# A change to a kernel

A Trainium2 kernel in Tile for eight cores. Each change is traced through the code before it is run; then its result is given, and at the end why.

## The inputs

From the reference program:

~~~python
D_MODEL = 1024
BATCH = 1
SEQ = 1024
DEPTH = 1
N_NSA_HEADS = 8
NSA_KV_GROUPS = 2
NSA_HEAD_DIM = 64
CMP_LEN = 32
CMP_STRIDE = 16
CMP_HIDDEN = 256
SLC_BLOCK = 64
SLC_TOP_N = 16
WINDOW = 512
N_MLA_HEADS = 8
MLA_NOPE_DIM = 64
MLA_ROPE_DIM = 32
MLA_V_DIM = 64
MLA_Q_LORA = 256
MLA_KV_LORA = 128
ROPE_THETA = 10000.0
MIX_WIDTH = N_NSA_HEADS * NSA_HEAD_DIM + N_MLA_HEADS * MLA_V_DIM
D_FF = -(-8 * D_MODEL // (3 * 256)) * 256
D_PLE = 256
QBLK = 128
ALPHA = (2 * DEPTH) ** 0.25
BETA = (8 * DEPTH) ** -0.25
LN_EPS = 1e-5
RMS_EPS = 1e-6
NEG_INF = -1e30
FORCE_SCORE = 1e6
NSA_KV_W = NSA_KV_GROUPS * NSA_HEAD_DIM
IN_SPLITS = (N_NSA_HEADS * NSA_HEAD_DIM, NSA_KV_W, NSA_KV_W, NSA_KV_W, NSA_KV_W, NSA_KV_W, NSA_KV_W,
             3 * N_NSA_HEADS, MLA_Q_LORA, MLA_KV_LORA, MLA_ROPE_DIM)
D_IN = sum(IN_SPLITS)
kernel_name = 'hybrid_nsa_mla_deepnorm_block'
_first_inputs = setup_float32
_narrow_inputs = setup_float32
~~~

The reference program's inputs, by name, type and shape, before any split over the cores:

~~~text
x: bfloat16 [1, 1024, 1024]
p: bfloat16 [1, 1, 1024, 256]
w_in: bfloat16 [1, 1024, 1720]
w_ck1: bfloat16 [1, 2048, 256]
w_ck2: bfloat16 [1, 256, 64]
pos_ck: bfloat16 [1, 32, 64]
w_cv1: bfloat16 [1, 2048, 256]
w_cv2: bfloat16 [1, 256, 64]
pos_cv: bfloat16 [1, 32, 64]
mla_q_norm: bfloat16 [1, 256]
w_uq: bfloat16 [1, 256, 768]
mla_kv_norm: bfloat16 [1, 128]
w_ukv: bfloat16 [1, 128, 1024]
w_out: bfloat16 [1, 1024, 1024]
ln1_g: bfloat16 [1, 1024]
ln1_b: bfloat16 [1, 1024]
w_up: bfloat16 [1, 1024, 5632]
w_down: bfloat16 [1, 2816, 1024]
ln2_g: bfloat16 [1, 1024]
ln2_b: bfloat16 [1, 1024]
w_ple_gate: bfloat16 [1, 1024, 1024]
w_ple: bfloat16 [1, 256, 1024]
ln3_g: bfloat16 [1, 1024]
ln3_b: bfloat16 [1, 1024]
~~~

## The kernel

This version passes the check below.

~~~python
import numpy as np
import ml_dtypes
import concourse.bass as bass
import concourse.tile as tile
from concourse import mybir
from concourse.kernels.custom_comms.operand import get_peer_info
from concourse.libnrt import PhysicalAddress
from concourse.replica_groups import logical_to_physical_core_id
BF = mybir.dt.bfloat16
F32 = mybir.dt.float32
FH = mybir.dt.float16
AF = mybir.ActivationFunctionType
ALU = mybir.AluOpType
AX = mybir.AxisListType.X
GROUP = [list(range(8))]
ALPHA = 2.0 ** 0.25
NEG = -1e30
VN_F = 136
VM_F = 66
def input_shard_spec():
    rows = ("core_a", "core_b", "hbm")
    return {"x": (None, rows, None), "p": (None, None, rows, None)}
def _tables():
    bf = ml_dtypes.bfloat16
    T = 1024
    pos = np.arange(T, dtype=np.float32)
    inv = (np.float32(10000.0) ** (-np.arange(16, dtype=np.float32) / np.float32(16))).astype(np.float32)
    ang = pos[:, None] * inv[None, :]
    cos, sin = np.cos(ang), np.sin(ang)
    rope = np.concatenate([cos, cos, -sin, sin], axis=1).astype(np.float32)
    kpos = np.arange(T)
    kaug = np.stack([(kpos // 128) * 128, kpos % 128, np.ones(T)])
    cend = np.arange(64) * 16 + 31
    caug = np.zeros((64, 64), np.float32)
    caug[0] = 1
    caug[1] = (cend // 128) * 128
    caug[2] = cend % 128
    caug[3] = 1
    qaug = np.zeros((8, 3, T), np.float32)
    for h in range(8):
        s = 2.0 ** -(h + 1)
        qaug[h, 0] = s
        qaug[h, 1] = s
        qaug[h, 2] = -s * (kpos // 128) * 128
    q = np.arange(128)
    causal_s = np.where(q[None, :] > q[:, None], NEG, 0.0)
    win_s = np.where(q[None, :] <= q[:, None], NEG, 0.0)
    tt = np.arange(T)
    cm = (cend[None, :] <= tt[:, None]) & (np.arange(64)[None, :] < 63)
    cmp_s = np.where(cm, 0.0, NEG).reshape(8, 128, 64).transpose(1, 0, 2).reshape(128, 512)
    cmp_t = np.where(cm.T, 0.0, NEG)
    hi = np.float32(np.asarray(ALPHA, np.float32).astype(bf))
    lo = np.float32(ALPHA) - hi
    sq = np.concatenate([causal_s, causal_s.T, win_s, win_s.T, cmp_s], axis=1)
    valid = (tt >= 31).astype(np.float32).reshape(8, 128).T
    return dict(
        idt=np.concatenate([np.eye(128), np.eye(128) * hi, np.eye(128) * lo], axis=1).astype(bf),
        rope=rope.astype(np.float16),
        kaug=kaug.astype(bf),
        caug=caug.astype(bf),
        qaug=qaug.reshape(8 * 3, T).astype(bf),
        sq=sq.astype(bf),
        cmpt=cmp_t.astype(bf),
        valid=np.ascontiguousarray(valid),
    )
def mix(tiles, pieces):
    for i, (scores, values) in enumerate(tiles):
        scores()
        for f in pieces[i] if i < len(pieces) else ():
            f()
        if i:
            tiles[i - 1][1]()
    return [tiles[-1][1]]
def kernel(tc, ins, outs):
    nc = tc.nc
    tabs = {k: nc.inline_tensor(np.ascontiguousarray(v), name="tab_" + k) for k, v in _tables().items()}
    dep = mybir.DependencyInfo(mybir.DependencyClass.Sync, mybir.DependencyReason.DATA)
    def after(inst, other):
        tc.add_manual_dep(inst.ins, other.ins.name, dep, reason="order of loads")
    order = tc.manual_schedule(engines={mybir.EngineType.PE, mybir.EngineType.DVE, mybir.EngineType.Activation, mybir.EngineType.SP, mybir.EngineType.Pool})
    order.__enter__()
    x = ins["x"][0]
    w_in = ins["w_in"][0].rearrange("(k p) n -> p k n", p=128)
    w_up = ins["w_up"][0].rearrange("(k p) n -> p k n", p=128)
    w_down = ins["w_down"][0].rearrange("(j p) n -> p j n", p=128)
    w_gate = ins["w_ple_gate"][0].rearrange("(k p) n -> p k n", p=128)
    w_ple = ins["w_ple"][0].rearrange("(k p) n -> p k n", p=128)
    keep = tc.alloc_tile_pool(name="keep", bufs=1)
    ones = keep.tile([128, 1], BF, name="ones")
    bigw = tc.alloc_tile_pool(name="bigw", bufs=1)
    ps = tc.alloc_tile_pool(name="ps", bufs=1, space=bass.MemoryType.PSUM)
    def bank(tag, dt=F32, shape=(128, 512)):
        return ps.tile(list(shape), dt, name=tag, tag=tag, bufs=2)
    xT = keep.tile([128, 8, 128], BF, name="xT")
    xTk = [xT[:, k, :] for k in range(8)]
    ident = keep.tile([128, 3, 128], BF, name="ident")
    MT = keep.tile([128, 8, 128], BF, name="MT")
    mhalf = keep.tile([128, 2], F32, name="mhalf")
    lnr = keep.tile([32, 128], BF, name="lnr")
    lnc = keep.tile([128, 32], F32, name="lnc")
    pr = keep.tile([128, 256], BF, name="pr")
    prT = keep.tile([128, 2, 128], BF, name="prT")
    nc.gpsimd.memset(mhalf[:], -0.5)
    wout = bigw.tile([128, 8, 1024], BF, name="wout", tag="wout")
    chunks = [(j, min(4, 22 - j)) for j in range(0, 22, 4)]
    wup = [bigw.tile([128, 8, 2, 512], BF, name="wup%d" % c, tag="wup%d" % c) for c in range(3)]
    att = tc.alloc_tile_pool(name="att", bufs=1)
    sq = att.tile([128, 512 + 512], BF, name="sq")
    masks = {n: sq[:, 128 * i:128 * (i + 1)] for i, n in enumerate(("cs", "ct", "ws", "wt"))}
    idm = ident[:, 0, :]
    cmps = sq[:, 512:1024].rearrange("p (b c) -> p b c", b=8)
    cmpt = att.tile([64, 1024], BF, name="cmpt")
    valid = att.tile([128, 8], F32, name="valid")
    N3 = att.tile([128, 3, 1024], BF, name="N3")
    C2 = att.tile([128, 2, 528], BF, name="C2")
    VN = att.tile([128, 8, VN_F], BF, name="VN")
    VM = att.tile([128, 8, VM_F], BF, name="VM")
    M2 = att.tile([128, 2, 1024], FH, name="M2")
    KC = att.tile([128, 64], BF, name="KC")
    VC = att.tile([64, 65], BF, name="VC")
    wc1 = att.tile([128, 2, 16, 256], BF, name="wc1")
    wc2 = att.tile([128, 2, 2, 64], BF, name="wc2")
    posr = att.tile([32, 2, 2, 64], BF, name="posr")
    idh = att.tile([128, 128], FH, name="idh")
    wk = tc.alloc_tile_pool(name="wk", bufs=1)
    Am = [wk.tile([128, 4, 128], FH, name="Am%d" % i) for i in range(2)]
    An = [wk.tile([128, 4, 128], BF, name="An%d" % i) for i in range(2)]
    gate = wk.tile([128, 8, 3], F32, name="gate")
    om = wk.tile([128, 8, 128], BF, name="om")
    SO = wk.tile([128, 8, 128], BF, name="SO")
    sel = wk.tile([128, 128], BF, name="sel")
    own = wk.tile([128, 1024], BF, name="own")
    R = wk.tile([128, 2, 2, 4], F32, name="R")
    okay = wk.tile([128, 16], BF, name="okay")
    low = wk.tile([1, 1], F32, name="low")
    flag = wk.tile([1, 1], mybir.dt.int32, name="flag")
    def score(qap, kap, hf, A, col, lo):
        parts = wk.tile([128, 4, 2], F32, name="parts", tag="parts", bufs=2)
        steps = []
        def piece(i, qb, cur, k):
            n = 128 * len(cur)
            s = bank("s")
            mm = []
            if lo and cur[0] == qb - 4:
                mm.append((0, "ws"))
            if cur[-1] == qb:
                mm.append((n - 128, "cs"))
            nc.tensor.matmul(s[:, 0:n], lhsT=qap(qb), rhs=kap(cur[0] * 128, n), start=True, stop=not mm)
            for jx, (o, m) in enumerate(mm):
                nc.tensor.matmul(s[:, o:o + 128], lhsT=idm, rhs=masks[m], start=False, stop=jx == len(mm) - 1)
            if hf:
                nc.vector.tensor_reduce(out=parts[:, i, k:k + 1], in_=s[:, 0:n], axis=AX, op=ALU.max)
            else:
                nc.vector.tensor_reduce(out=A[:, i, col:col + 1], in_=s[:, 0:n], axis=AX, op=ALU.max, negate=True)
        for i in range(4):
            qb = 4 * hf + i
            blocks = list(range(max(0, qb - 4) if lo else 0, qb + 1))
            h = min(4, (len(blocks) + 1) // 2) if hf else 4
            for k, cur in enumerate(c for c in (blocks[:h], blocks[h:]) if c):
                steps.append(lambda i=i, qb=qb, cur=cur, k=k: piece(i, qb, cur, k))
        if hf:
            steps.append(lambda: nc.vector.tensor_reduce(out=A[:, :, col], in_=parts[:], axis=AX, op=ALU.max, negate=True))
        return steps
    def put_max(A, dst, hf):
        dt = A[:].dtype
        p = bank("s", dt, (128, 4, 128))
        for i in range(4):
            nc.tensor.transpose(p[:, i, :], A[:, i, :], idh[:] if dt == FH else idm)
        nc.vector.tensor_copy(out=dst[96:128, 0, hf * 512:(hf + 1) * 512], in_=p[96:128, :, :].rearrange("p a b -> p (a b)"))
    def packs(hf, lo):
        if hf == 0:
            return [[[(0, 0, 4)], [(1, 1, 3), (3, 3, 1)]], [[(2, 2, 2)]]]
        if lo:
            return [[[(3, 4, 4)], [(4, 4, 4)]], [[(2, 4, 3), (0, 4, 1)], [(5, 5, 3), (7, 7, 1)]], [[(1, 4, 2), (6, 6, 2)]]]
        return [[[(0, 4, 4)], [(1, 4, 4)]], [[(2, 4, 4)], [(3, 4, 4)]], [[(4, 4, 4)], [(5, 5, 3), (7, 7, 1)]], [[(6, 6, 2)]]]
    spare = []
    def attend(qap, kap, vap, hf, lo, fin):
        hold = []
        out = []
        def scores(tiles, where):
            st = spare.pop() if spare else bank("st", F32, (128, 1024))
            pT = wk.tile([128, 1024], BF, name="pT", tag="pT", bufs=4)
            for bi, banks in enumerate(tiles):
                off = 512 * bi
                for kb, q0, n in banks:
                    mm = []
                    if q0 == kb:
                        mm.append((0, "ct"))
                    if lo and q0 <= kb + 4 < q0 + n:
                        mm.append(((kb + 4 - q0) * 128, "wt"))
                    nc.tensor.matmul(st[:, off:off + n * 128], lhsT=kap(kb * 128, 128), rhs=qap(q0 * 128, n * 128), start=True, stop=not mm)
                    for jx, (o, m) in enumerate(mm):
                        nc.tensor.matmul(st[:, off + o:off + o + 128], lhsT=idm, rhs=masks[m], start=False, stop=jx == len(mm) - 1)
                    for i in range(n):
                        where.append((kb, q0 + i, pT[:, off + i * 128:off + (i + 1) * 128]))
                    off += n * 128
            nc.scalar.activation(out=pT[:, 0:off], in_=st[:, 0:off], func=AF.Exp)
        def values(where, last):
            first = not hold
            if first:
                hold.append(bank("o", F32, (128, 4, 128)))
            o = hold[0]
            for jx, (kb, q, p) in enumerate(where):
                nc.tensor.matmul(o[:, q - 4 * hf, 0:65], lhsT=p, rhs=vap(kb), start=first and jx == 0, stop=last and jx == len(where) - 1)
            if last:
                fin(o)
        all_ = packs(hf, lo)
        for ti, tiles in enumerate(all_):
            where = []
            out.append((lambda tiles=tiles, where=where: scores(tiles, where),
                        lambda where=where, ti=ti: values(where, ti == len(all_) - 1)))
        return out
    def scale_out(o, hf, g, dst):
        r = wk.tile([128, 4], F32, name="r", tag="r", bufs=4)
        inv = R[:, hf, g - 1, :] if g else r[:]
        nc.vector.reciprocal(out=inv, in_=o[:, :, 64])
        if g is not None:
            nc.vector.tensor_tensor(out=r[:], in0=inv, in1=gate[:, 4 * hf:4 * hf + 4, g], op=ALU.mult)
        nc.vector.tensor_tensor(out=dst, in0=o[:, :, 0:64], in1=r[:].unsqueeze(2).to_broadcast([128, 4, 64]), op=ALU.mult)
    def own_scores(hf, eng=nc.vector):
        h = slice(hf * 512, (hf + 1) * 512)
        for i in range(2):
            eng.tensor_tensor(out=own[64 * i:64 * i + 64, h], in0=N3[0:64, 0, h], in1=N3[0:64, 1 + i, h], op=ALU.mult)
    def shift_rows(hf):
        s = bank("s")
        h = slice(hf * 512, (hf + 1) * 512)
        nc.tensor.matmul(s[:], lhsT=sel[:], rhs=own[:, h], start=True, stop=True)
        (nc.scalar.copy if hf else nc.vector.tensor_copy)(out=N3[96:98, 0, h], in_=s[96:98, :])
    def max_rows(hf, r, n):
        s = bank("s", BF, (128, 4, 128))
        h = slice(hf * 512, (hf + 1) * 512)
        for i in range(4):
            nc.tensor.transpose(s[:, i, :], An[hf][:, i, :], idm)
        nc.vector.tensor_copy(out=N3[r:r + n, 0, h], in_=s[r:r + n, :, :].rearrange("p a b -> p (a b)"))
    def check():
        nc.vector.tensor_scalar(out=okay[:], in0=R[:].rearrange("p a b c -> p (a b c)"), scalar1=1e-30, scalar2=None, op0=ALU.is_ge)
        s = bank("s")
        nc.tensor.matmul(s[0:1, 0:16], lhsT=ones[:], rhs=okay[:], start=True, stop=True)
        nc.vector.tensor_reduce(out=low[:], in_=s[0:1, 0:16], axis=AX, op=ALU.min)
        nc.vector.tensor_scalar(out=flag[:], in0=low[:], scalar1=127.5, scalar2=None, op0=ALU.is_lt)
    def s_mla(hf):
        return score(lambda qb: M2[:, 0, qb * 128:(qb + 1) * 128], lambda c, n: M2[:, 1, c:c + n], hf, Am[hf], 96, False)
    def t_mla(hf):
        return attend(lambda c, n: M2[:, 0, c:c + n], lambda c, n: M2[:, 1, c:c + n], lambda kb: VM[:, kb, 0:65], hf, False,
                      lambda o: scale_out(o, hf, None, om[:, 4 * hf:4 * hf + 4, 64:128]))
    qb_ = lambda qb: N3[:, 0, qb * 128:(qb + 1) * 128]
    def s_slc(hf):
        return score(qb_, lambda c, n: N3[:, 1, c:c + n], hf, An[hf], 96, False)
    def s_win(hf):
        return score(qb_, lambda c, n: N3[:, 2, c:c + n], hf, An[hf], 97, True)
    def s_cmp(hf):
        s = bank("s")
        for i in range(4):
            qb = 4 * hf + i
            nc.tensor.matmul(s[:, i * 64:(i + 1) * 64], lhsT=qb_(qb), rhs=KC[:], start=True, stop=False)
            nc.tensor.matmul(s[:, i * 64:(i + 1) * 64], lhsT=idm, rhs=cmps[:, qb, :], start=False, stop=True)
        nc.vector.tensor_reduce(out=An[hf][:, :, 64], in_=s[:, 0:256].rearrange("p (a b) -> p a b", a=4), axis=AX, op=ALU.max, negate=True)
    qt = lambda c, n: N3[:, 0, c:c + n]
    ot = [[wk.tile([128, 4, 64], F32, name="ot%d%d" % (hf, i)) for i in range(3)] for hf in range(2)]
    def t_slc(hf):
        return attend(qt, lambda c, n: N3[:, 1, c:c + n], lambda kb: VN[:, kb, 0:65], hf, False,
                      lambda o: scale_out(o, hf, 1, ot[hf][1][:]))
    def t_cmp(hf):
        hold = []
        def scores():
            st = spare.pop() if spare else bank("st", F32, (128, 1024))
            nc.tensor.matmul(st[0:64, 0:512], lhsT=KC[:], rhs=qt(hf * 512, 512), start=True, stop=False)
            nc.tensor.matmul(st[0:64, 0:512], lhsT=idm[0:64, 0:64], rhs=cmpt[:, hf * 512:(hf + 1) * 512], start=False, stop=True)
            pT = wk.tile([64, 512], BF, name="pTc", tag="pTc", bufs=2)
            hold.append(pT)
            nc.scalar.activation(out=pT[:], in_=st[0:64, 0:512], func=AF.Exp)
        def values():
            o = bank("s", F32, (128, 4, 128))
            for i in range(4):
                nc.tensor.matmul(o[:, i, 0:65], lhsT=hold[0][:, i * 128:(i + 1) * 128], rhs=VC[:], start=True, stop=True)
            r = wk.tile([128, 4], F32, name="r", tag="r", bufs=4)
            nc.vector.reciprocal(out=r[:], in_=o[:, :, 64])
            nc.vector.tensor_tensor(out=r[:], in0=r[:], in1=gate[:, 4 * hf:4 * hf + 4, 0], op=ALU.mult)
            nc.vector.tensor_tensor(out=ot[hf][0][:], in0=o[:, :, 0:64], in1=r[:].unsqueeze(2).to_broadcast([128, 4, 64]), op=ALU.mult)
            nc.vector.tensor_tensor(out=om[:, 4 * hf:4 * hf + 4, 0:64], in0=ot[hf][0][:], in1=ot[hf][2][:], op=ALU.add)
        return [(scores, values)]
    def t_win(hf):
        def fin(o):
            scale_out(o, hf, 2, ot[hf][2][:])
            nc.gpsimd.tensor_tensor(out=ot[hf][2][:], in0=ot[hf][1][:], in1=ot[hf][2][:], op=ALU.add)
        return attend(qt, lambda c, n: N3[:, 2, c:c + n], lambda kb: VN[:, kb, 65:130], hf, True, fin)
    def flip(hf):
        p = bank("s", BF, (128, 4, 128))
        for i in range(4):
            nc.tensor.transpose(p[:, i, :], om[:, 4 * hf + i, :], idm)
        return nc.vector.tensor_copy(out=SO[:, 4 * hf:4 * hf + 4, :], in_=p[:])
    def compress():
        hb = wk.tile([128, 4, 1], F32, name="hb")
        u = wk.tile([128, 4, 64], F32, name="u")
        w = wk.tile([128, 4, 64], F32, name="w")
        hT = wk.tile([128, 4, 64], BF, name="hT")
        hold = []
        def part(kv, half):
            if not hold:
                hold.append(bank("o"))
                nc.tensor.matmul(hold[0][:, 0:260], lhsT=idm, rhs=zero[:], start=True, stop=False)
            ph = hold[0]
            c0 = (kv * 2 + half) * 65
            for l in range(16):
                c = l if l < 8 else l + 8
                e = c0 + (l >= 8)
                nc.tensor.matmul(ph[:, e:e + 64], lhsT=wc1[:, kv, l, half * 128:(half + 1) * 128], rhs=C2[:, kv, c:c + 8 * 63 + 1:8],
                                 start=False, stop=kv + half == 2 and l == 15)
        def gelu():
            h4 = hold[0][:, 0:260].rearrange("p (a b) -> p a b", a=4)
            nc.vector.tensor_reduce(out=hb[:], in_=h4[:, :, 0::64], axis=AX, op=ALU.add)
            nc.vector.tensor_tensor(out=u[:], in0=h4[:, :, 1:65], in1=hb[:].to_broadcast([128, 4, 64]), op=ALU.add)
            nc.gpsimd.tensor_tensor(out=w[:], in0=u[:], in1=u[:], op=ALU.mult)
            nc.gpsimd.tensor_scalar(out=w[:], in0=w[:], scalar1=0.044715, scalar2=1.0, op0=ALU.mult, op1=ALU.add)
            nc.gpsimd.tensor_tensor(out=w[:], in0=w[:], in1=u[:], op=ALU.mult)
        def gelu2():
            nc.scalar.activation(out=w[:], in_=w[:], func=AF.Tanh, scale=0.7978845608028654)
            nc.vector.scalar_tensor_tensor(out=hT[:], in0=w[:], scalar=1.0, in1=u[:], op0=ALU.add, op1=ALU.mult)
        def out():
            pkv = bank("o")
            for half in range(2):
                nc.tensor.matmul(pkv[0:64, 0:64], lhsT=wc2[:, 0, half, :], rhs=hT[:, half, :], start=half == 0, stop=half == 1)
            for half in range(2):
                nc.tensor.matmul(pkv[0:64, 64:128], lhsT=hT[:, 2 + half, :], rhs=wc2[:, 1, half, :], start=half == 0, stop=half == 1)
            for dst, c in ((KC[0:64, :], 0), (VC[:, 0:64], 64)):
                nc.vector.tensor_scalar(out=dst, in0=pkv[0:64, c:c + 64], scalar1=0.5, scalar2=None, op0=ALU.mult)
            nc.vector.memset(VC[:, 64:65], 1.0)
        return [lambda kv=kv, half=half: part(kv, half) for kv in range(2) for half in range(2)] + [gelu, gelu2, out]
    def gates():
        nc.scalar.activation(out=gate[:], in_=VN[:, :, 130:133], func=AF.Tanh, scale=0.5)
        nc.vector.tensor_scalar(out=gate[:], in0=gate[:], scalar1=0.5, scalar2=0.5, op0=ALU.mult, op1=ALU.add)
        nc.vector.tensor_tensor(out=gate[:, :, 0], in0=gate[:, :, 0], in1=valid[:], op=ALU.mult)
    pj = tc.alloc_tile_pool(name="pj", bufs=1, side="right")
    xr = pj.tile([128, 1024], BF, name="xr")
    rope = pj.tile([128, 64], FH, name="rope")
    win = pj.tile([128, 8, 1720], BF, name="win")
    wuq = pj.tile([128, 2, 768], BF, name="wuq")
    wukv = pj.tile([128, 1024], BF, name="wukv")
    gb = pj.tile([3, 128], BF, name="gb")
    gf = pj.tile([128, 3], F32, name="gf")
    idle = pj.tile([128, 512], BF, name="idle")
    def warm(n, rhs, tag="s"):
        d = bank(tag)
        for i in range(n):
            nc.tensor.matmul(d[:], lhsT=rhs[:, 0:128] if len(rhs.shape) == 2 else ident[:, 0, :], rhs=rhs, start=True, stop=True)
    flight = []
    def load(out, in_, first=None, depth=4):
        d = nc.sync.dma_start(out=out, in_=in_)
        if first is not None:
            after(d, first)
        if len(flight) >= depth:
            after(d, flight[-depth])
        flight.append(d)
    pid_s = nc.sync.partition_id()
    nc.sync.dma_start(out=xr[:], in_=x)
    nc.scalar.dma_start(out=ident[:].rearrange("p a b -> p (a b)"), in_=tabs["idt"][:, :])
    for c0, c1_ in ((768, 1304), (0, 512), (1304, 1720)):
        for k in (0, 4):
            load(win[:, k:k + 4, c0:c1_], w_in[:, k:k + 4, c0:c1_])
        if c0 == 768:
            nc.scalar.dma_start(out=gb[0:2, :], in_=ins["mla_q_norm"][0].rearrange("(k p) -> k p", p=128))
            nc.scalar.dma_start(out=gb[2:3, :], in_=ins["mla_kv_norm"][0:1, :])
            nc.scalar.dma_start(out=rope[:], in_=tabs["rope"][bass.ds(nc.scalar.partition_id() * 128, 128), :])
    SN = pj.tile([64, 8, 3, 128], BF, name="SN")
    SC = pj.tile([128, 8, 2, 64], BF, name="SC")
    SVN = pj.tile([128, 8, VN_F], BF, name="SVN")
    SVM = pj.tile([128, 8, VM_F], BF, name="SVM")
    SM = pj.tile([96, 8, 2, 128], FH, name="SM")
    zero = wk.tile([128, 260], BF, name="zero")
    nc.vector.memset(idle[:], 0.0)
    nc.vector.memset(ones[:], 1.0)
    nc.vector.memset(N3[64:128, :, :], 0.0)
    nc.gpsimd.memset(SVN[:], 1.0)
    nc.gpsimd.memset(SVM[:], 1.0)
    nc.gpsimd.memset(N3[96:97, 1, :], 1.0)
    nc.gpsimd.memset(N3[96:98, 2, :], 1.0)
    nc.gpsimd.memset(N3[96:97, 2, :], 0.0)
    nc.gpsimd.memset(M2[96:128, :, :], 0.0)
    nc.gpsimd.memset(M2[96:97, 1, :], 1.0)
    nc.vector.memset(sel[:], 0.0)
    nc.vector.memset(sel[0:64, 96:97], -1.0)
    nc.vector.memset(sel[64:128, 97:98], -1.0)
    for t in Am + An + [zero]:
        nc.gpsimd.memset(t[:], 0.0)
    nc.sync.dma_start(out=N3[65:68, 1:3, :], in_=tabs["kaug"][:, :].unsqueeze(1).to_broadcast([3, 2, 1024]))
    nc.sync.dma_start(out=N3[65:68, 0, :], in_=tabs["qaug"][bass.ds(pid_s * 3, 3), :])
    load(sq[:, 0:512], tabs["sq"][:, 0:512])
    load(wukv[:], ins["w_ukv"][0])
    load(wuq[:], ins["w_uq"][0].rearrange("(k p) n -> p k n", p=128))
    warm(5, idle[:])
    nc.vector.tensor_copy(out=idh[:], in_=idm)
    pt = bank("s", BF, (128, 8, 128))
    for k in range(8):
        nc.tensor.transpose(pt[:, k, :], xr[:, k * 128:(k + 1) * 128], idm)
    nc.vector.tensor_copy(out=xT[:, 0:4, :], in_=pt[:, 0:4, :])
    nc.vector.tensor_copy(out=xT[:, 4:8, :], in_=pt[:, 4:8, :])
    warm(5, idle[:])
    def featT(dst, cols):
        for k in range(8):
            nc.tensor.matmul(dst, lhsT=win[:, k, cols:cols + 128], rhs=xT[:, k, :], start=(k == 0), stop=(k == 7))
    def tok(dst, c0, n):
        for k in range(8):
            nc.tensor.matmul(dst, lhsT=xT[:, k, :], rhs=win[:, k, c0:c0 + n], start=(k == 0), stop=(k == 7))
    kT = pj.tile([128, 2, 128], BF, name="kT")
    tV = pj.tile([128, 280], BF, name="tV")
    pkk = bank("o", F32, (128, 4, 128))
    featT(pkk[:, 0, :], 768)
    featT(pkk[:, 1, :], 1024)
    pt3 = bank("s")
    tok(pt3[:, 0:152], 1152, 152)
    tok(pt3[:, 152:280], 896, 128)
    nc.vector.tensor_copy(out=kT[:], in_=pkk[:, 0:2, :])
    nc.scalar.copy(out=tV[:], in_=pt3[:, 0:280])
    for g in range(2):
        nc.vector.tensor_copy(out=SN[:, 4 * g:4 * g + 4, 1:3, :], in_=kT[64 * g:64 * g + 64, :, :].unsqueeze(1).to_broadcast([64, 4, 2, 128]))
    for g in range(2):
        nc.vector.tensor_copy(out=SVN[:, 4 * g:4 * g + 4, 0:64], in_=tV[:, 152 + 64 * g:216 + 64 * g].unsqueeze(1).to_broadcast([128, 4, 64]))
        nc.vector.tensor_copy(out=SVN[:, 4 * g:4 * g + 4, 65:129], in_=tV[:, 64 * g:64 + 64 * g].unsqueeze(1).to_broadcast([128, 4, 64]))
    nc.vector.tensor_copy(out=SVN[:, :, 130:133], in_=tV[:, 128:152].rearrange("p (h c) -> p h c", c=3))
    pqn = [bank("o", F32, (128, 4, 128)), bank("s", F32, (128, 4, 128))]
    for k0 in (0, 4):
        for i in range(4):
            for k in range(k0, k0 + 4):
                nc.tensor.matmul(pqn[i // 2][:, i % 2, :], lhsT=win[:, k, 128 * i:128 * i + 128], rhs=xT[:, k, :],
                                 start=i % 2 == 0 and k == 0, stop=i % 2 == 1 and k == 7)
    nc.scalar.activation(out=SN[:, 0:4:2, 0, :], in_=pqn[0][0:64, 0:2, :], func=AF.Copy, scale=0.125)
    nc.scalar.activation(out=SN[:, 1:4:2, 0, :], in_=pqn[0][64:128, 0:2, :], func=AF.Copy, scale=0.125)
    nc.vector.tensor_scalar(out=SN[:, 4::2, 0, :], in0=pqn[1][0:64, 0:2, :], scalar1=0.125, scalar2=None, op0=ALU.mult)
    sndone = nc.vector.tensor_scalar(out=SN[:, 5::2, 0, :], in0=pqn[1][64:128, 0:2, :], scalar1=0.125, scalar2=None, op0=ALU.mult)
    cctx = tc.collective(replica_groups=GROUP, shared_outs=[N3[0:64], C2[:, :, 8:520], VN[:], VM[:], M2[0:96]], sems=5)
    cc = cctx.__enter__()
    sm = cc.sems
    i3 = cc.remote_dma_broadcast_einops(N3[0:64, :, :].rearrange("p s (r t) -> p s r t", r=8), SN[:], remote_sem=sm[3], rearrange="R p S s t -> S p s R t")
    i4 = cc.remote_dma_broadcast_einops(VN[:], SVN[:], remote_sem=sm[4], rearrange="R p S f -> S p R f")
    for k in (0, 4):
        load(win[:, k:k + 4, 512:768], w_in[:, k:k + 4, 512:768], sndone)
    for i, n in enumerate(("pos_ck", "pos_cv")):
        nc.sync.dma_start(out=posr[:, i, :, :], in_=ins[n][0].unsqueeze(1).to_broadcast([32, 2, 64]))
    nc.sync.dma_start(out=KC[64:128, :], in_=tabs["caug"][:, :])
    nc.sync.dma_start(out=valid[:], in_=tabs["valid"][:, :])
    def load_wc1(pieces, first=None):
        for i, q in pieces:
            l = slice(4 * q, 4 * q + 4)
            load(wc1[:, i, l, :], ins[("w_ck1", "w_cv1")[i]][0].rearrange("(l p) n -> p l n", p=128)[:, l, :], first)
    load_wc1([(0, 0), (0, 1), (0, 2)])
    def positions():
        pp = bank("o", BF, (128, 2, 32))
        for i in range(2):
            nc.tensor.transpose(pp[:, i, :], posr[:, i, :, :].rearrange("p a b -> p (a b)"), idm[0:32, 0:32])
        for d in range(2):
            for c in range(2):
                nc.vector.tensor_copy(out=C2[64 * d:64 * d + 64, :, 520 * c:520 * c + 8], in_=pp[64 * d:64 * d + 64, :, 16 * c + d:16 * c + 16:2])
    pg_ = bank("o", BF, (128, 1024))
    nc.tensor.transpose(pg_[:, 0:3], gb[:], idm[0:3, 0:3])
    nc.vector.tensor_copy(out=gf[:], in_=pg_[:, 0:3])
    latT = pj.tile([128, 3, 128], FH, name="latT")
    sqT = pj.tile([128, 3, 128], BF, name="sqT")
    rs = pj.tile([128, 2], F32, name="rs")
    rstd = pj.tile([128, 2], F32, name="rstd")
    rq = pj.tile([128, 1], F32, name="rq")
    qs = pj.tile([128, 9, 96], FH, name="qs")
    ks_ = pj.tile([128, 8, 96], FH, name="ks_")
    def latents(dst, i0, n, there=False):
        for i in range(0 if there else n):
            featT(dst[:, i, :], 1304 + 128 * (i0 + i))
        nc.scalar.activation(out=sqT[:, i0:i0 + n, :], in_=dst[:, 0:n, :], func=AF.Square)
        for i in range(n):
            nc.vector.tensor_scalar(out=latT[:, i0 + i, :], in0=dst[:, i, :], scalar1=gf[:, i0 + i:i0 + i + 1], scalar2=None, op0=ALU.mult)
    def scale_of(c, i0, n):
        for i in range(n):
            nc.tensor.matmul(pk[1 - c][:, 64 + c:65 + c], lhsT=sqT[:, i0 + i, :], rhs=ones[:], start=(i == 0), stop=(i == n - 1))
        nc.vector.tensor_scalar(out=rs[:, c:c + 1], in0=pk[1 - c][:, 64 + c:65 + c], scalar1=1.0 / (128 * n), scalar2=1e-6, op0=ALU.mult, op1=ALU.add)
        nc.gpsimd.tensor_tensor(out=rstd[:, c:c + 1], in0=rs[:, c:c + 1], in1=mhalf[:, 0:1], op=ALU.pow)
    plk = bank("o", F32, (128, 4, 128))
    plq = bank("o", F32, (128, 4, 128))
    pk = [bank("s") for i in range(2)]
    latents(plk, 2, 1)
    tok(pk[0][:, 0:32], 1688, 32)
    nc.vector.tensor_copy(out=qs[:, 8, 64:96], in_=pk[0][:, 0:32])
    featT(plq[:, 0, :], 1304)
    scale_of(1, 2, 1)
    featT(plq[:, 1, :], 1432)
    latents(plq, 0, 2, True)
    pv = bank("st", F32, (128, 1024))
    pq = bank("st", F32, (128, 1024))
    for i in range(2):
        nc.tensor.matmul(pv[:, i * 512:(i + 1) * 512], lhsT=latT[:, 2, :], rhs=wukv[:, i * 512:(i + 1) * 512], start=True, stop=True)
    scale_of(0, 0, 2)
    for i in range(2):
        nc.tensor.matmul(pq[:, 0:512], lhsT=latT[:, i, :], rhs=wuq[:, i, 0:512], start=(i == 0), stop=(i == 1))
    for i in range(2):
        nc.tensor.matmul(pq[:, 512:768], lhsT=latT[:, i, :], rhs=wuq[:, i, 512:768], start=(i == 0), stop=(i == 1))
    pv3 = pv[:].rearrange("p (h d) -> p h d", h=8)
    pq3 = pq[:, 0:768].rearrange("p (h d) -> p h d", h=8)
    nc.vector.tensor_scalar(out=rq[:], in0=rstd[:, 0:1], scalar1=96.0 ** -0.5, scalar2=None, op0=ALU.mult)
    nc.scalar.activation(out=ks_[:, :, 0:64], in_=pv3[:, :, 0:64], func=AF.Copy, scale=rstd[:, 1:2])
    nc.vector.tensor_scalar(out=qs[:, 0:8, 64:96], in0=pq3[:, :, 64:96], scalar1=rq[:, 0:1], scalar2=None, op0=ALU.mult)
    nc.scalar.activation(out=qs[:, 0:8, 0:64], in_=pq3[:, :, 0:64], func=AF.Copy, scale=rq[:, 0:1])
    nc.scalar.activation(out=SVM[:, :, 0:64], in_=pv3[:, :, 64:128], func=AF.Copy, scale=rstd[:, 1:2])
    ra = pj.tile([128, 9, 32], FH, name="ra")
    rb = pj.tile([128, 9, 32], FH, name="rb")
    bc = lambda ap, n: ap.unsqueeze(1).to_broadcast([128, 9, n])
    nc.vector.tensor_tensor(out=ra[:], in0=qs[:, :, 64:96], in1=bc(rope[:, 0:32], 32), op=ALU.mult)
    nc.vector.tensor_tensor(out=rb[:, :, 0:16], in0=qs[:, :, 80:96], in1=bc(rope[:, 32:48], 16), op=ALU.mult)
    nc.vector.tensor_tensor(out=rb[:, :, 16:32], in0=qs[:, :, 64:80], in1=bc(rope[:, 48:64], 16), op=ALU.mult)
    nc.vector.tensor_tensor(out=qs[:, :, 64:96], in0=ra[:], in1=rb[:], op=ALU.add)
    warm(4, idle[:])
    nc.vector.tensor_copy(out=ks_[:, :, 64:96], in_=qs[:, 8, 64:96].unsqueeze(1).to_broadcast([128, 8, 32]))
    def heads():
        tq = bank("o", FH, (128, 8, 128))
        tk = [bank("s", FH, (128, 8, 128)), bank("o", FH, (128, 8, 128))]
        for h in range(8):
            nc.tensor.transpose(tq[0:96, h, :], qs[:, h, :], idh[:])
        for h in range(8):
            nc.tensor.transpose(tk[h // 4][0:96, h % 4, :], ks_[:, h, :], idh[:])
        nc.vector.tensor_copy(out=SM[:, :, 0, :], in_=tq[0:96, :, :])
        done = nc.scalar.copy(out=SM[:, 0:4, 1, :], in_=tk[0][0:96, 0:4, :])
        nc.vector.tensor_copy(out=SM[:, 4:8, 1, :], in_=tk[1][0:96, 0:4, :])
        i0 = cc.remote_dma_broadcast_einops(M2[0:96, :, :].rearrange("p s (r t) -> p s r t", r=8), SM[:], remote_sem=sm[0], rearrange="R p S s t -> S p s R t")
        i1 = cc.remote_dma_broadcast_einops(VM[:], SVM[:], remote_sem=sm[1], rearrange="R p S f -> S p R f")
        return i0, i1, done
    cc.wait_inc(sm[3], i3, acquire=[N3[0:64]])
    own_scores(1, nc.gpsimd)
    cc.wait_inc(sm[4], i4, acquire=[VN[:]])
    i0, i1, sent1 = heads()
    shift_rows(1)
    cT = pj.tile([128, 2, 2, 64], BF, name="cT")
    pca = bank("o", F32, (128, 4, 128))
    featT(pca[:, 0, :], 512)
    featT(pca[:, 1, :], 640)
    nc.vector.tensor_copy(out=cT[:], in_=pca[:, 0:2, :].rearrange("p c (t e) -> p c e t", e=2))
    for g in range(2):
        for par in range(2):
            nc.vector.tensor_copy(out=SC[64 * par:64 * par + 64, 4 * g:4 * g + 4, :, :],
                                  in_=cT[64 * g:64 * g + 64, :, par, :].unsqueeze(1).to_broadcast([64, 4, 2, 64]))
    i2 = cc.remote_dma_broadcast_einops(C2[:, :, 8:520].rearrange("p s (r t) -> p s r t", r=8), SC[:], remote_sem=sm[2], rearrange="R p S s t -> S p s R t")
    own_scores(0)
    cc.wait_inc(sm[0], i0, acquire=[M2[0:96]])
    cc.wait_inc(sm[1], i1, acquire=[VM[:]])
    cc.wait_inc(sm[2], i2, acquire=[C2[:, :, 8:520]])
    cctx.__exit__(None, None, None)
    pj.release()
    load_wc1([(0, 3)], sent1)
    load_wc1([(1, q) for q in range(4)])
    load(sq[:, 512:1024], tabs["sq"][:, 512:1024])
    load(cmpt[:], tabs["cmpt"][:, :])
    nc.sync.dma_start(out=wc2[:, 0, :, :], in_=ins["w_ck2"][0].rearrange("(l p) n -> p l n", p=128))
    nc.sync.dma_start(out=wc2[:, 1, :, :], in_=ins["w_cv2"][0].rearrange("(l p) n -> p l n", p=128))
    for i, n in enumerate(("ln1_g", "ln1_b", "ln2_g", "ln2_b")):
        nc.sync.dma_start(out=lnr[8 * i:8 * i + 8, :], in_=ins[n][0].rearrange("(k p) -> k p", p=128))
    nc.sync.dma_start(out=pr[:], in_=ins["p"][0, 0])
    late = tc.alloc_tile_pool(name="late", bufs=1, side="right")
    wup += [late.tile([128, 8, 2, 512], BF, name="wup%d" % c) for c in range(3, 6)]
    wo = ins["w_out"][0]
    for g in range(2):
        for half in range(2):
            r = 512 * g + 256 * half
            load(wout[64 * g:64 * g + 64, 4 * half:4 * half + 4, :], wo[r:r + 256, :].rearrange("(h p) n -> p h n", p=64))
    def load_up(c, first=None):
        j, n = chunks[c]
        for g in range(2):
            b = 2816 * g + j * 128
            for k in range(0, 8, 4):
                load(wup[c][:, k:k + 4, g, 0:n * 128], w_up[:, k:k + 4, b:b + n * 128], first)
    for c in range(2):
        load_up(c)
    c = compress()
    m1, m0 = s_mla(1), s_mla(0)
    s1, s0, w1, w0, a1, a0, k1, k0 = t_slc(1), t_slc(0), t_win(1), t_win(0), t_mla(1), t_mla(0), t_cmp(1), t_cmp(0)
    S = lambda t: [t[0]]
    V = lambda t: [t[1]]
    pm = lambda hf: [lambda: put_max(Am[hf], M2, hf)]
    cm = lambda hf: [lambda: s_cmp(hf)]
    cr = lambda hf: [lambda: max_rows(hf, 64, 1)]
    for f in (S(s1[0]) + S(s1[1]) + [gates] + [lambda: shift_rows(0)] + V(s1[0]) + S(s1[2]) + [positions] + m1[0:1] + V(s1[1]) + m1[1:2] + S(s1[3])
              + m1[2:3] + V(s1[2]) + m1[3:4] + S(w1[0]) + m1[4:5] + V(s1[3]) + m1[5:6] + S(w1[1]) + m1[6:7] + c[0:1] + V(w1[0]) + m1[7:8]
              + S(w1[2]) + c[1:2] + m1[8:10] + V(w1[1]) + c[2:3] + S(s0[0]) + pm(1) + c[3:4] + V(w1[2]) + S(s0[1]) + c[4:5] + m0[0:1] + S(a1[0])
              + V(s0[0]) + m0[1:2] + V(s0[1]) + S(a1[1]) + m0[2:3] + V(a1[0]) + c[5:6] + S(a1[2]) + m0[3:4] + V(a1[1]) + c[6:7] + S(a1[3]) + pm(0)
              + V(a1[2]) + S(w0[0]) + cm(1) + V(a1[3]) + S(w0[1]) + cm(0) + S(a0[0]) + V(w0[0]) + cr(1) + cr(0) + V(w0[1]) + S(k1[0]) + [check] + S(k0[0])
              + V(k1[0]) + S(a0[1]) + V(k0[0]) + V(a0[0]) + V(a0[1]) + [lambda: flip(1)]):
        f()
    def exact_rows(hf):
        for f in s_slc(hf) + s_win(hf):
            f()
        max_rows(hf, 96, 2)
    sent = flip(0)
    plc = bank("o", BF, (128, 1024))
    nc.tensor.transpose(plc[:, 0:32], lnr[:], idm[0:32, 0:32])
    for k in range(2):
        nc.tensor.transpose(plc[:, 128 * (k + 1):128 * (k + 2)], pr[:, k * 128:(k + 1) * 128], idm)
    plcopy = nc.vector.tensor_copy(out=lnc[:], in_=plc[:, 0:32])
    nc.vector.tensor_scalar(out=prT[:], in0=plc[:, 128:384].rearrange("p (a b) -> p a b", a=2), scalar1=0.5, scalar2=None, op0=ALU.mult)
    def pieces(t):
        return [(t[0][:, 0:512], 0, 512), (t[1][:, 0:256], 512, 256), (t[1][:, 512:768], 768, 256)]
    def residual(dst, src, start=True, stop=False):
        for d, c, w in dst:
            for k in range(w // 128):
                for a in (1, 2):
                    nc.tensor.matmul(d[:, k * 128:(k + 1) * 128], lhsT=src[c // 128 + k][:], rhs=ident[:, a, :],
                                     start=start and k == 0 and a == 1, stop=stop and k == w // 128 - 1 and a == 2)
    acc = [bank("st", F32, (128, 1024)) for n in range(2)]
    accp = pieces(acc)
    residual(accp, xTk)
    redo = nc.values_load(flag[0:1, 0:1], min_val=0, max_val=1)
    with tc.If(redo != 0):
        spare.extend(acc * 8)
        for d, c, w in accp:
            nc.tensor.matmul(d[:, 0:128], lhsT=idm, rhs=zero[:, 0:128], start=False, stop=True)
        for hf in range(2):
            exact_rows(hf)
            mix(t_slc(hf) + t_win(hf) + t_cmp(hf), [])[0]()
            flip(hf)
        spare.clear()
        residual(accp, xTk)
    with tc.collective(replica_groups=GROUP, shared_outs=[MT[:]], sems=1) as cc:
        inc = cc.remote_dma_broadcast_einops(MT[:], SO[:], remote_sem=cc.sems[0], rearrange="R p S t -> S p R t")
        for c in range(2, 6):
            load_up(c, sent)
        cc.wait_inc(cc.sems[0], inc, acquire=[MT[:]])
    wk.release()
    att.release()
    ff = tc.alloc_tile_pool(name="ff", bufs=1, reuse_waits="tile")
    wdown = ff.tile([128, 22, 1024], BF, name="wdown")
    wple = ff.tile([128, 2, 1024], BF, name="wple")
    g3 = ff.tile([128, 1024], BF, name="g3")
    b3 = ff.tile([128, 1024], BF, name="b3")
    nc.sync.dma_start(out=wple[:], in_=w_ple)
    for h in range(2):
        for j in range(0, 22, 8):
            n = min(8, 22 - j)
            nc.sync.dma_start(out=wdown[:, j:j + n, 512 * h:512 * h + 512], in_=w_down[:, j:j + n, 512 * h:512 * h + 512])
    nc.sync.dma_start(out=g3[:], in_=ins["ln3_g"][0:1, :].to_broadcast([128, 1024]))
    nc.sync.dma_start(out=b3[:], in_=ins["ln3_b"][0:1, :].to_broadcast([128, 1024]))
    def moments(src, st=None):
        mv = ff.tile([128, 4], F32, name="mv", tag="mv", bufs=2)
        if st is None:
            st = ff.tile([128, 3, 6], F32, name="st6", tag="st6", bufs=2)
            for i, (d, c, w) in enumerate(src):
                nc.vector.bn_stats(out=st[:, i, :], in_=d)
        nc.vector.bn_aggr(out=mv[:, 0:2], in_=st[:].rearrange("p a b -> p (a b)"))
        nc.vector.tensor_scalar(out=mv[:, 3:4], in0=mv[:, 1:2], scalar1=1e-5, scalar2=None, op0=ALU.add)
        nc.gpsimd.tensor_tensor(out=mv[:, 3:4], in0=mv[:, 3:4], in1=mhalf[:, 0:1], op=ALU.pow)
        nc.vector.tensor_scalar(out=mv[:, 2:3], in0=mv[:, 0:1], scalar1=-1.0, scalar2=None, op0=ALU.mult)
        return mv
    def normed(src, c, name, fill):
        mv = moments(src)
        fill()
        xc = ff.tile([128, 1024], BF, name="xc", tag="xc", bufs=2)
        diag = ff.tile([128, 128], BF, name="diag", tag="diag", bufs=2)
        nc.scalar.activation(out=xc[:, 0:512], in_=src[0][0], func=AF.Identity, bias=mv[:, 2:3])
        for d, c0, w in src[1:]:
            nc.vector.tensor_scalar(out=xc[:, c0:c0 + w], in0=d, scalar1=mv[:, 0:1], scalar2=None, op0=ALU.subtract)
        nc.vector.tensor_scalar(out=diag[:], in0=ident[:, 0, :], scalar1=mv[:, 3:4], scalar2=None, op0=ALU.mult)
        dst = [ff.tile([128, 128], BF, name=name + str(k)) for k in range(8)]
        pt = [bank("s", F32, (128, 4, 128)) for i in range(2)]
        for k in (0, 2, 4, 6, 1, 3, 5, 7):
            nc.tensor.matmul(pt[k % 2][:, k // 2, :], lhsT=xc[:, k * 128:(k + 1) * 128], rhs=diag[:], start=True, stop=True)
        for k in range(8):
            if k % 2:
                nc.vector.tensor_scalar(out=dst[k][:], in0=pt[1][:, k // 2, :], scalar1=lnc[:, c + k:c + k + 1], scalar2=lnc[:, c + 8 + k:c + 9 + k], op0=ALU.mult, op1=ALU.add)
            else:
                nc.scalar.activation(out=dst[k][:], in_=pt[0][:, k // 2, :], func=AF.Identity, scale=lnc[:, c + k:c + k + 1], bias=lnc[:, c + 8 + k:c + 9 + k])
        return dst
    for d, c, w in accp:
        for k in range(8):
            nc.tensor.matmul(d, lhsT=MT[:, k, :], rhs=wout[:, k, c:c + w], start=False, stop=k == 7)
    wgate = bigw.tile([128, 8, 1024], BF, name="wgate", tag="wout")
    for k in range(0, 8, 4):
        nc.sync.dma_start(out=wgate[:, k:k + 4, :], in_=w_gate[:, k:k + 4, :])
    x1T = normed(accp, 0, "x1T", lambda: warm(7, MT[:, 0:4, :], "o"))
    ple = ff.tile([128, 1024], F32, name="ple")
    def ple_half(dst, stop):
        for n in range(2):
            for k in range(2):
                nc.tensor.matmul(dst[n][:], lhsT=prT[:, k, :], rhs=wple[:, k, n * 512:(n + 1) * 512], start=k == 0, stop=stop and k == 1)
    hT = ff.tile([128, 22, 128], BF, name="hTf")
    for ci, (j0, n) in enumerate(chunks):
        pg = bank("s", F32, (128, 4, 128))
        pu = bank("o", F32, (128, 4, 128))
        for dst, g in ((pg, 0), (pu, 1)):
            for k in range(8):
                for i in range(n):
                    nc.tensor.matmul(dst[:, i, :], lhsT=wup[ci][:, k, g, i * 128:(i + 1) * 128], rhs=x1T[k][:], start=k == 0 and i == 0, stop=k == 7 and i == n - 1)
        th = ff.tile([128, 4, 128], F32, name="th", tag="th", bufs=2)
        nc.scalar.activation(out=th[:, 0:n, :], in_=pg[:, 0:n, :], func=AF.Tanh, scale=0.5)
        nc.vector.scalar_tensor_tensor(out=th[:, 0:n, :], in0=th[:, 0:n, :], scalar=1.0, in1=pg[:, 0:n, :], op0=ALU.add, op1=ALU.mult)
        nc.vector.scalar_tensor_tensor(out=hT[:, j0:j0 + n, :], in0=th[:, 0:n, :], scalar=0.5, in1=pu[:, 0:n, :], op0=ALU.mult, op1=ALU.mult)
    pp = [bank("o") for n in range(2)]
    ple_half(pp, True)
    for n in range(2):
        nc.scalar.activation(out=ple[:, n * 512:(n + 1) * 512], in_=pp[n][:], func=AF.Copy)
    accp = pieces([bank("st", F32, (128, 1024)) for n in range(2)])
    residual(accp, x1T)
    for d, c, w in accp:
        for j in range(22):
            nc.tensor.matmul(d, lhsT=hT[:, j, :], rhs=wdown[:, j, c:c + w], start=False, stop=j == 21)
    base = [bank("o") for n in range(2)]
    basep = [(base[0][:], 0, 512), (base[1][:], 512, 512)]
    def fill():
        ple_half(base, False)
        warm(4, wdown[:, 0, 0:512], "s")
    x2T = normed(accp, 16, "x2T", fill)
    gt = pieces([bank("st", F32, (128, 1024)) for n in range(2)])
    sg = ff.tile([128, 1024], F32, name="sg")
    r3 = ff.tile([128, 1024], F32, name="r3")
    for i, (d, c, w) in enumerate(gt):
        for k in range(8):
            nc.tensor.matmul(d, lhsT=x2T[k][:], rhs=wgate[:, k, c:c + w], start=k == 0, stop=k == 7)
        if i == 0:
            residual(basep, x2T, False, True)
    st3 = ff.tile([128, 3, 6], F32, name="st3")
    for i, (d, c, w) in enumerate(gt):
        h = slice(c, c + w)
        nc.scalar.activation(out=sg[:, h], in_=d, func=AF.Tanh, scale=0.5)
        nc.vector.tensor_tensor(out=sg[:, h], in0=sg[:, h], in1=ple[:, h], op=ALU.mult)
        nc.vector.tensor_tensor(out=r3[:, h], in0=sg[:, h], in1=base[c // 512][:, c % 512:c % 512 + w], op=ALU.add)
        nc.vector.bn_stats(out=st3[:, i, :], in_=r3[:, h])
    mv = moments(None, st3)
    y = [ff.tile([128, 512], BF, name="y%d" % n) for n in range(2)]
    a, b = slice(0, 512), slice(512, 1024)
    nc.vector.scalar_tensor_tensor(out=sg[:, a], in0=r3[:, a], scalar=mv[:, 0:1], in1=g3[:, a], op0=ALU.subtract, op1=ALU.mult)
    nc.vector.scalar_tensor_tensor(out=sg[:, b], in0=r3[:, b], scalar=mv[:, 0:1], in1=g3[:, b], op0=ALU.subtract, op1=ALU.mult)
    nc.vector.scalar_tensor_tensor(out=y[0][:], in0=sg[:, a], scalar=mv[:, 3:4], in1=b3[:, a], op0=ALU.mult, op1=ALU.add)
    nc.scalar.activation(out=sg[:, b], in_=sg[:, b], func=AF.Copy, scale=mv[:, 3:4])
    nc.vector.tensor_tensor(out=y[1][:], in0=sg[:, b], in1=b3[:, b], op=ALU.add)
    order.__exit__(None, None, None)
    Y = [bigw.tile([128, 8, 512], BF, name="Y%d" % n, tag="wup%d" % n) for n in range(2)]
    o3 = outs[0][0].rearrange("(r p) f -> p r f", p=128)
    with tc.collective(replica_groups=GROUP, shared_outs=[Y[0][:], Y[1][:]], sems=2) as cc:
        for arm in tc.SwitchCoreId([mybir.EngineType.Pool, mybir.EngineType.SP]):
            r = arm.logical % 8
            at = [PhysicalAddress.from_phys(logical_to_physical_core_id(arm.logical - r + i, arm.node_id_4), node_id=arm.node_id_4) for i in range(8)]
            to = [get_peer_info(at[i], at[0]) for i in range(1, 8)]
            if r:
                peer = to[r - 1]
                for n in range(2):
                    cc.remote_dma(Y[n][:, r, :], y[n][:], remote_sem=cc.sems[n], pid=peer.peer_pid, routing_id=peer.peer_routing_id,
                                  dma_engine_mask=peer.peer_dma_mask)
            else:
                for n in range(2):
                    nc.sync.dma_start(out=o3[:, 0, 512 * n:512 * n + 512], in_=y[n][:])
                cc.wait_entry_barrier(synchronizes=[Y[0][:], Y[1][:]])
                for n in range(2):
                    cc.wait_inc(cc.sems[n], sum(bin(p.peer_dma_mask).count("1") for p in to), acquire=[Y[n][:]])
                    nc.sync.dma_start(out=o3[:, 1:8, 512 * n:512 * n + 512], in_=Y[n][:, 1:8, :])
    ff.release()
    late.release()
    ps.release()
    bigw.release()
    keep.release()
~~~

## The check

Each version is built for the chip and then run in the instruction-level simulator with its race detector on. The run must end, and the outputs must be finite and agree with the reference within bounds. A version can fail by a data race, a semaphore race, a deadlock, NaN or inf, wrong values, a read of memory that it has not written, or a refusal by the build. The simulator fills memory that was never written with NaN and refuses most reads of bytes that still belong to an earlier tile. Tile gives a tile its slot at its first write; tiles of one tag take their slots in the order in which the code first writes them, while other ready work may be reordered; a deadlock over slots is found when the kernel is built. The race detector takes semaphore waits and drains, with what follows from them, as order. Queue order serves between TensorE's matmuls and transposes, except in the row-tile case below; on another engine it does not order a compute instruction's write after an earlier compute instruction's read, whatever the distance. It also counts as data races, when nothing orders them, two engines on one PSUM bank and 32-partition quadrant, reads included; two matmuls from different row tiles of one tiling mode into one bank and quadrant; and two Pool instructions in which different Q7 cores both read or both write the same 16 partitions, the cores being counted from each operand's start partition. A wait on an engine's compute instruction covers its earlier compute instructions. Most reads of SBUF or PSUM bytes last written under another tensor's name are refused, padding included.

## Change 1, to the kernel above

~~~diff
--- before.py
+++ after.py
@@ -576,20 +576,13 @@
               + m1[2:3] + V(s1[2]) + m1[3:4] + S(w1[0]) + m1[4:5] + V(s1[3]) + m1[5:6] + S(w1[1]) + m1[6:7] + c[0:1] + V(w1[0]) + m1[7:8]
               + S(w1[2]) + c[1:2] + m1[8:10] + V(w1[1]) + c[2:3] + S(s0[0]) + pm(1) + c[3:4] + V(w1[2]) + S(s0[1]) + c[4:5] + m0[0:1] + S(a1[0])
               + V(s0[0]) + m0[1:2] + V(s0[1]) + S(a1[1]) + m0[2:3] + V(a1[0]) + c[5:6] + S(a1[2]) + m0[3:4] + V(a1[1]) + c[6:7] + S(a1[3]) + pm(0)
-              + V(a1[2]) + S(w0[0]) + cm(1) + V(a1[3]) + S(w0[1]) + cm(0) + S(a0[0]) + V(w0[0]) + cr(1) + cr(0) + V(w0[1]) + S(k1[0]) + [check] + S(k0[0])
-              + V(k1[0]) + S(a0[1]) + V(k0[0]) + V(a0[0]) + V(a0[1]) + [lambda: flip(1)]):
+              + cm(1) + V(a1[2]) + cm(0) + S(w0[0]) + V(a1[3]) + S(w0[1]) + cr(1) + cr(0) + S(a0[0]) + V(w0[0]) + S(k1[0]) + V(w0[1]) + S(k0[0])
+              + [check] + V(k1[0]) + S(a0[1]) + V(k0[0]) + V(a0[0]) + V(a0[1])):
         f()
     def exact_rows(hf):
         for f in s_slc(hf) + s_win(hf):
             f()
         max_rows(hf, 96, 2)
-    sent = flip(0)
-    plc = bank("o", BF, (128, 1024))
-    nc.tensor.transpose(plc[:, 0:32], lnr[:], idm[0:32, 0:32])
-    for k in range(2):
-        nc.tensor.transpose(plc[:, 128 * (k + 1):128 * (k + 2)], pr[:, k * 128:(k + 1) * 128], idm)
-    plcopy = nc.vector.tensor_copy(out=lnc[:], in_=plc[:, 0:32])
-    nc.vector.tensor_scalar(out=prT[:], in0=plc[:, 128:384].rearrange("p (a b) -> p a b", a=2), scalar1=0.5, scalar2=None, op0=ALU.mult)
     def pieces(t):
         return [(t[0][:, 0:512], 0, 512), (t[1][:, 0:256], 512, 256), (t[1][:, 512:768], 768, 256)]
     def residual(dst, src, start=True, stop=False):
@@ -601,6 +594,12 @@
     acc = [bank("st", F32, (128, 1024)) for n in range(2)]
     accp = pieces(acc)
     residual(accp, xTk)
+    plc = bank("o", BF, (128, 1024))
+    nc.tensor.transpose(plc[:, 0:32], lnr[:], idm[0:32, 0:32])
+    for k in range(2):
+        nc.tensor.transpose(plc[:, 128 * (k + 1):128 * (k + 2)], pr[:, k * 128:(k + 1) * 128], idm)
+    flip(1)
+    sent = flip(0)
     redo = nc.values_load(flag[0:1, 0:1], min_val=0, max_val=1)
     with tc.If(redo != 0):
         spare.extend(acc * 8)
@@ -616,6 +615,8 @@
         inc = cc.remote_dma_broadcast_einops(MT[:], SO[:], remote_sem=cc.sems[0], rearrange="R p S t -> S p R t")
         for c in range(2, 6):
             load_up(c, sent)
+        nc.vector.tensor_copy(out=lnc[:], in_=plc[:, 0:32])
+        nc.vector.tensor_scalar(out=prT[:], in0=plc[:, 128:384].rearrange("p (a b) -> p a b", a=2), scalar1=0.5, scalar2=None, op0=ALU.mult)
         cc.wait_inc(cc.sems[0], inc, acquire=[MT[:]])
     wk.release()
     att.release()
~~~

### Trace

1. The diff, hunk by hunk.
 - Hunk 1, emission list: `cm(1)`, `cm(0)` move ahead of `S(w0[0])`; `cr(1) + cr(0)` ahead of `S(a0[0])`; `check` after `S(k0[0])`; `flip(1)` leaves. Touches PSUM tags s, o, st, tiles An, N3 row 64, R, pT.
 - Hunk 1, below the list: `sent = flip(0)`, the `plc` transposes and their two DVE readers leave.
 - Hunk 2: after `residual(accp, xTk)` come `plc` (tag o), its three transposes, `flip(1)`, `sent = flip(0)`.
 - Hunk 3: the writes of `lnc` and `prT` go inside the second collective, before `cc.wait_inc`.

2. Is every list item still emitted once? New tail: cm1, V a1[2], cm0, S w0[0], V a1[3], S w0[1], cr1, cr0, S a0[0], V w0[0], S k1, V w0[1], S k0, check, V k1, S a0[1], V k0, V a0[0], V a0[1]. `packs(0, lo)` gives two packs, so w0 and a0 are complete. Only `flip(1)` moved out, and it reappears.

3. Does `s_cmp` have its inputs? It reads `KC[:]`, whose rows 0:64 are written by `out`, that is `c[6:7]`, emitted before `S(a1[3])` and so before `cm(1)`. Rows 64:128 come from the `caug` load. `cmps` comes from the `sq[:, 512:1024]` load. Row 64 of N3 q must still be zero here: both cm calls precede both cr calls, and `memset(N3[64:128, :, :], 0.0)` holds until then.

4. Does the earlier `max_rows(hf, 64, 1)` disturb the window scores? It writes `N3[64:65, 0, h]`. `S(w0[0])` and `S(w0[1])` are both emitted before it, and Tile tracks the write after those reads. Key row 64 of `N3[:, 1:3]` is zero anyway, since the memsets and `kaug` fill only 65:68 and 96:98. `S(k1[0])` and `S(k0[0])` need the row and follow cr. An[hf] column 64 is written by cm first.

5. Does `S(a0[0])` still follow `pm(0)`, which writes M2 rows 96:128 for half 0? Yes, `pm(0)` stands before `cm(1)`.

6. pT has bufs=4. Live sets: at `S(w0[0])`, a1[3] and w0[0]; at `S(a0[0])`, w0[0], w0[1], a0[0], three; at `S(a0[1])`, a0[0] and a0[1]. pTc has k1 and k0 with bufs=2. Each st tile is freed by its Exp, so two slots suffice.

7. Tag o up to the If: a1 closes at `V(a1[3])`, w0 opens at `V(w0[0])` and closes at `V(w0[1])`, a0 follows. At most two are open. Tag s: put_max, cm, cr, check and the cmp values each open and close with their DVE reader in order.

8. `check` reads all of R: slices for slc and win of both halves. The last writer is w0's `scale_out`, in `V(w0[1])`, emitted two items earlier. `V(k0[0])` reads `ot[0][2]` after the Pool add from that same `fin`. Both orders are kept.

9. Flips: om half 1 is written by a1's and k1's tails, half 0 by a0's and k0's, all emitted before `flip(1)`. `residual` now precedes on PE, taking both st slots; their last readers are Exps already emitted, which wait on nothing later.

10. The riskiest span: `plc` stays live across `tc.If`, since its readers stand in the collective. Does the branch starve for tag o? acc holds both st slots, which `spare.extend(acc * 8)` covers; o has no such cover. In the branch, `mix(t_slc(hf) + t_win(hf) + t_cmp(hf), [])` runs values in order: slc opens o and `fin(o)` closes it before win opens its own; `t_cmp` uses s. Thus one o tile is live at a time, four in sequence. One of two slots is held by plc, the other suffices, because slots come from a free pool. DVE emits slc's `scale_out` before win's, so no cycle forms.

11. Are plc's bytes kept? Its bank is its own until DVE reads it, so the branch's matmuls cannot clear or overwrite it. The Trainium skill's PSUM page confines a `first_mm` clear to one bank, and it clears bits only. The next o tile afterwards is `warm(7, ..., "o")`, after the readers.

12. lnc and prT live in `keep`; first reads are `normed` and `ple_half`, both after the collective. The tensor_copy and tensor_scalar each have one PSUM input and an SBUF output, legal on VectorE. They precede `wait_inc` and depend on PE work from before the If. The dropped name `plcopy` has no other use printed.

13. Does `load_up(c, sent)` still have a valid anchor? `sent` is flip(0)'s copy, issued unconditionally before the If. The branch's rewrite of SO follows on DVE, and the broadcast reads SO after it.

14. Forecast: no fault is found. The riskiest access is the DVE read of `plc` beyond the If, closed by `fin(o)` leaving one o tile live inside the branch. A small doubt remains over slot choice inside the If. The version should pass.

Verdict before the run: it passes the check (chance of passing: 84 in 100).

### Result

The version deadlocked.

~~~text
concourse.bass_interp.DeadlockException: Deadlock detected!
Tile o_1086 (needed by I-1030, BassTileConditionalBlock from kernel.py::604) is waiting for a slot of tag 'o' (without tag= or offset=, a tile's tag is its name) of pool 'ps' (bufs=2); only 1 of that tag's slots is held (by o_1000), but this control-flow block can't start until as many are free as its body uses.
If the tiles on a line above must be live at the same time, raise bufs= for their tag or give some of them another tag.
Core 0, ins I-1354, InstRemoteDMABroadcastHostgenTriggerAnt from kernel.py::614 deadlocked waiting for instruction I-1030, BassTileConditionalBlock from kernel.py::604 to start in instruction I-1354
Core 0, ins I-1355, InstRegisterAlu from kernel.py::614 deadlocked waiting for instruction I-1354, InstRemoteDMABroadcastHostgenTriggerAnt from kernel.py::614 to start in instruction I-1355
Core 0, ins I-1356, InstRemoteDMABroadcastHostgenTriggerAnt from kernel.py::615 deadlocked waiting for instruction I-1337, InstTensorCopy from kernel.py::291 to complete in instruction I-1356
Core 0, ins I-1356, InstRemoteDMABroadcastHostgenTriggerAnt from kernel.py::615 deadlocked waiting for instruction I-1148, InstTensorCopy from kernel.py::291 to complete in instruction I-1356
Core 0, ins I-1356, InstRemoteDMABroadcastHostgenTriggerAnt from kernel.py::615 deadlocked waiting for instruction I-1354, InstRemoteDMABroadcastHostgenTriggerAnt from kernel.py::614 to complete in instruction I-1356
Core 0, ins I-1356, InstRemoteDMABroadcastHostgenTriggerAnt from kernel.py::615 deadlocked waiting for instruction I-1355, InstRegisterAlu from kernel.py::614 to start in instruction I-1356
Core 0, ins I-1357, InstDMACopy from kernel.py::348 deadlocked waiting for instruction I-1030, BassTileConditionalBlock from kernel.py::604 to start in instruction I-1357
[cut]
~~~

## Trying a fix

Step 10 found `plc` live across `tc.If` and wrongly let one `o` slot suffice. The message's `o_1086` is in the block from line 604, and `o_1000`, likely `plc`, holds one of bufs=2, while the body's successive `o` tiles need both slots free before it starts.

~~~diff
--- before.py
+++ after.py
@@ -595,8 +595,4 @@
     accp = pieces(acc)
     residual(accp, xTk)
-    plc = bank("o", BF, (128, 1024))
-    nc.tensor.transpose(plc[:, 0:32], lnr[:], idm[0:32, 0:32])
-    for k in range(2):
-        nc.tensor.transpose(plc[:, 128 * (k + 1):128 * (k + 2)], pr[:, k * 128:(k + 1) * 128], idm)
     flip(1)
     sent = flip(0)
@@ -612,4 +608,8 @@
         spare.clear()
         residual(accp, xTk)
+    plc = bank("o", BF, (128, 1024))
+    nc.tensor.transpose(plc[:, 0:32], lnr[:], idm[0:32, 0:32])
+    for k in range(2):
+        nc.tensor.transpose(plc[:, 128 * (k + 1):128 * (k + 2)], pr[:, k * 128:(k + 1) * 128], idm)
     with tc.collective(replica_groups=GROUP, shared_outs=[MT[:]], sems=1) as cc:
         inc = cc.remote_dma_broadcast_einops(MT[:], SO[:], remote_sem=cc.sems[0], rearrange="R p S t -> S p R t")
~~~

With `plc` first written after the If, both `o` slots can be free when the block starts, and the two DVE readers stay inside the collective. `acc` still spans the block, but `spare` lends it to the body. `lnr`, `pr` and `ident` live in `keep`, and `lnc` and `prT` are first read later. The next `o` tile, in `warm`, follows the readers. The remaining risk is a fault in the reordered list that the deadlock hid; it looks small. Chance of passing: 88 in 100.

The patched version passed the check.

The run bears out that moving `plc`'s first write behind the `tc.If` removes the deadlock; it was not run on a chip. The patch cures the fault and keeps the two DVE readers inside the collective. It gives up the change's placing of the three `plc` transposes ahead of the flips and the block. Both readers could instead go before the If, as in the kernel above.

## Why change 1 failed

The rule that decides the case stands in the message: a control-flow block cannot start until as many slots of a tag are free as its body uses. `plc` could not give its slot back in time, because the kernel runs under `tc.manual_schedule` with DVE listed, and its two readers were emitted behind the block. In the kernel before the change both readers followed the transposes directly, ahead of the If, so the slot could be free by then. The failing version is stopped at its build, so no program of it reaches a chip.

The trace in hindsight. Step 10 reached the right place and closed it wrongly: "One of two slots is held by plc, the other suffices, because slots come from a free pool." It assumed that the branch takes slots tile by tile, as straight-line code does. Its count was right: four o tiles, one live at a time. But peak liveness is not what the block asks for.

The printed code gave the warning: `acc` holds both st slots across the same If, and `spare.extend(acc * 8)` lets the body's score steps reuse them instead of opening st tiles. Step 10 quoted that line and noted that o has no such cover, then argued the point away by liveness. Step 14's forecast rests on the same argument and falls with it.

Step 12 checked the readers' operands, their PE inputs and the later uses of their results, but not that DVE's fixed order puts them behind the block they must release. The patched version leaves them there, which is harmless once `plc` is first written after the block.

To carry over. When a change leaves a pool tile live across a `tc.If`, count the slots of its tag that the body uses, not the body's peak of live tiles, and check that the remaining free slots, together with any already held by tiles that the body itself uses (as `acc` here), cover them. If the tile's last reader stands after the block in the same `tc.manual_schedule` region, on a listed engine that the block uses too, nothing can free the slot first.
